# A change to a kernel

A Trainium2 kernel in Tile. Each change is traced through the code before it is run; then its result is given, and at the end why.

## The reference

~~~python
import jax, jax.numpy as jnp
from jax import lax
import numpy as np
D_MODEL = 2048
BATCH = 1
SEQ = 512
DEPTH = 1
HEAD_DIM = 128
N_Q_HEADS = 8
N_KV_HEADS = 2
Q_GROUP = N_Q_HEADS // N_KV_HEADS
ATTN_W = N_Q_HEADS * HEAD_DIM
KV_W = N_KV_HEADS * HEAD_DIM
Q_BLOCK = 128
ROPE_AXIS_DIM = HEAD_DIM // 2
ROPE_THETA = 10000.0
GRID_W = 64
CONV_W = D_MODEL // 2
CONV_K = 3
OFF_Q = 0
OFF_K = OFF_Q + ATTN_W
OFF_V = OFF_K + KV_W
OFF_CH = OFF_V + KV_W
OFF_CB = OFF_CH + CONV_W
OFF_CC = OFF_CB + CONV_W
OFF_GA = OFF_CC + CONV_W
OFF_GC = OFF_GA + D_MODEL
W_IN = OFF_GC + D_MODEL
PEER_HEADS = 8
PEER_N_KEYS = 128
PEER_N_EXPERTS = PEER_N_KEYS * PEER_N_KEYS
PEER_DK = 256
PEER_HALF = PEER_DK // 2
PEER_TOPK = 16
PEER_CHUNK = 128
PLE_DIM = 256
EPS = 1e-6
kernel_name = 'hybrid_gqa_shortconv_peer_encoder_block'
def rms_norm(x, g):
    xf = x.astype(jnp.float32)
    y = xf * lax.rsqrt(jnp.mean(xf * xf, axis=-1, keepdims=True) + EPS)
    return (y * g.astype(jnp.float32)).astype(x.dtype)
def axial_rope_tables(S):
    rows = S // GRID_W
    row = jnp.repeat(jnp.arange(rows, dtype=jnp.int32), GRID_W, total_repeat_length=S)
    col = jnp.tile(jnp.arange(GRID_W, dtype=jnp.int32), rows)
    inv = ROPE_THETA ** (-jnp.arange(0, ROPE_AXIS_DIM, 2, dtype=jnp.float32) / ROPE_AXIS_DIM)
    ang_r = row.astype(jnp.float32)[:, None] * inv[None, :]
    ang_c = col.astype(jnp.float32)[:, None] * inv[None, :]
    ang = jnp.concatenate([ang_r, ang_r, ang_c, ang_c], axis=-1)
    return jnp.cos(ang), jnp.sin(ang)
def apply_rope(x, cos, sin):
    xf = x.astype(jnp.float32)
    xs = xf.reshape(*x.shape[:-1], 2, 2, ROPE_AXIS_DIM // 2)
    rot = jnp.stack([-xs[..., 1, :], xs[..., 0, :]], axis=-2).reshape(x.shape)
    return (xf * cos[None, :, None, :] + rot * sin[None, :, None, :]).astype(x.dtype)
def block_attention(q, k, v):
    B, S = q.shape[0], q.shape[1]
    nblk = S // Q_BLOCK
    qb = q.reshape(B, nblk, Q_BLOCK, N_KV_HEADS, Q_GROUP, HEAD_DIM).transpose(1, 0, 3, 4, 2, 5)
    kt = k.transpose(0, 2, 1, 3)
    vt = v.transpose(0, 2, 1, 3)
    scale = HEAD_DIM ** -0.5
    def one_block(qblk):
        s = jnp.einsum('bkgqd,bksd->bkgqs', qblk, kt).astype(jnp.float32) * scale
        pr = jax.nn.softmax(s, axis=-1).astype(vt.dtype)
        return jnp.einsum('bkgqs,bksd->bkgqd', pr, vt)
    o = lax.map(one_block, qb)
    return o.transpose(1, 0, 4, 2, 3, 5).reshape(B, S, ATTN_W)
def short_conv(u, w):
    return lax.conv_general_dilated(
        u, w[:, None, :].astype(u.dtype), window_strides=(1,), padding=((1, 1),),
        dimension_numbers=('NWC', 'WIO', 'NWC'), feature_group_count=u.shape[-1])
def peer(h, w_q, sub_keys, u, v):
    B, S, D = h.shape
    T = B * S
    hc = h.reshape(T // PEER_CHUNK, PEER_CHUNK, D)
    def one_chunk(xc):
        q = (xc @ w_q).reshape(PEER_CHUNK, PEER_HEADS, 2, PEER_HALF)
        s = jnp.einsum('thpc,hpnc->thpn', q, sub_keys).astype(jnp.float32)
        sv, si = lax.top_k(s, PEER_TOPK)
        cand = (sv[:, :, 0, :, None] + sv[:, :, 1, None, :]).reshape(PEER_CHUNK, PEER_HEADS, PEER_TOPK * PEER_TOPK)
        cidx = (si[:, :, 0, :, None] * PEER_N_KEYS + si[:, :, 1, None, :]).reshape(PEER_CHUNK, PEER_HEADS, PEER_TOPK * PEER_TOPK)
        tv, tpos = lax.top_k(cand, PEER_TOPK)
        eidx = jnp.take_along_axis(cidx, tpos, axis=-1)
        gate = jax.nn.softmax(tv, axis=-1).astype(xc.dtype)
        a = jnp.einsum('td,thkd->thk', xc, u[eidx])
        hid = jax.nn.gelu(a, approximate=False) * gate
        return jnp.einsum('thk,thkd->td', hid, v[eidx])
    return lax.map(one_chunk, hc).reshape(B, S, D)
def setup_inputs(seed: int = 0) -> dict:
    key = jax.random.key(seed)
    ks = jax.random.split(key, 20)
    f32 = jnp.float32
    nrm = lambda k, shape, s: jax.random.normal(k, shape, f32) * s
    gain = lambda k, shape: 1.0 + 0.05 * jax.random.normal(k, shape, f32)
    return {
        'x': nrm(ks[0], (BATCH, SEQ, D_MODEL), 1.0),
        'p': nrm(ks[1], (DEPTH, BATCH, SEQ, PLE_DIM), 1.0),
        'g_mix': gain(ks[2], (DEPTH, D_MODEL)),
        'w_in': nrm(ks[3], (DEPTH, D_MODEL, W_IN), D_MODEL ** -0.5),
        'g_q': gain(ks[4], (DEPTH, HEAD_DIM)),
        'g_k': gain(ks[5], (DEPTH, HEAD_DIM)),
        'conv_w': nrm(ks[6], (DEPTH, CONV_K, CONV_W), CONV_K ** -0.5),
        'w_attn_out': nrm(ks[7], (DEPTH, ATTN_W, D_MODEL), ATTN_W ** -0.5),
        'w_conv_out': nrm(ks[8], (DEPTH, CONV_W, D_MODEL), CONV_W ** -0.5),
        'w_out': nrm(ks[9], (DEPTH, D_MODEL, D_MODEL), D_MODEL ** -0.5),
        'g_ffn': gain(ks[10], (DEPTH, D_MODEL)),
        'w_peer_q': nrm(ks[11], (DEPTH, D_MODEL, PEER_HEADS * PEER_DK), D_MODEL ** -0.5),
        'peer_sub_keys': nrm(ks[12], (DEPTH, PEER_HEADS, 2, PEER_N_KEYS, PEER_HALF), PEER_HALF ** -0.5),
        'peer_u': nrm(ks[13], (DEPTH, PEER_N_EXPERTS, D_MODEL), D_MODEL ** -0.5),
        'peer_v': nrm(ks[14], (DEPTH, PEER_N_EXPERTS, D_MODEL), PEER_HEADS ** -0.5),
        'g_ple': gain(ks[15], (DEPTH, D_MODEL)),
        'w_ple': nrm(ks[16], (DEPTH, PLE_DIM, D_MODEL), PLE_DIM ** -0.5),
        'w_ple_gate': nrm(ks[17], (DEPTH, D_MODEL, D_MODEL), D_MODEL ** -0.5),
    }
def reference(x, p, g_mix, w_in, g_q, g_k, conv_w, w_attn_out, w_conv_out, w_out,
              g_ffn, w_peer_q, peer_sub_keys, peer_u, peer_v, g_ple, w_ple, w_ple_gate):
    B, S, _ = x.shape
    cos, sin = axial_rope_tables(S)
    for i in range(DEPTH):
        h = rms_norm(x, g_mix[i])
        z = h @ w_in[i]
        q = z[..., OFF_Q:OFF_K].reshape(B, S, N_Q_HEADS, HEAD_DIM)
        k = z[..., OFF_K:OFF_V].reshape(B, S, N_KV_HEADS, HEAD_DIM)
        v = z[..., OFF_V:OFF_CH].reshape(B, S, N_KV_HEADS, HEAD_DIM)
        c_h = z[..., OFF_CH:OFF_CB]
        c_b = z[..., OFF_CB:OFF_CC]
        c_c = z[..., OFF_CC:OFF_GA]
        gate_a = z[..., OFF_GA:OFF_GC]
        gate_c = z[..., OFF_GC:W_IN]
        q = apply_rope(rms_norm(q, g_q[i]), cos, sin)
        k = apply_rope(rms_norm(k, g_k[i]), cos, sin)
        y_attn = block_attention(q, k, v) @ w_attn_out[i]
        y_conv = (c_b * short_conv(c_c * c_h, conv_w[i])) @ w_conv_out[i]
        merged = jax.nn.sigmoid(gate_a) * y_attn + jax.nn.sigmoid(gate_c) * y_conv
        x = x + merged @ w_out[i]
        x = x + peer(rms_norm(x, g_ffn[i]), w_peer_q[i], peer_sub_keys[i], peer_u[i], peer_v[i])
        x = x + (p[i] @ w_ple[i]) * jax.nn.sigmoid(rms_norm(x, g_ple[i]) @ w_ple_gate[i])
    return x
_drawn_inputs = setup_inputs
def setup_inputs(seed=0):
    import zlib
    import numpy as np
    out = dict(_drawn_inputs(seed))
    spreads = {}
    factors = {'g_q': 8.0, 'g_k': 7.56, 'g_ple': 6.606}
    for name, (base, spread) in spreads.items():
        noise = np.random.default_rng([zlib.crc32(name.encode()), seed]).standard_normal(out[name].shape)
        drawn = base * np.exp(spread * noise) if base else spread * noise
        out[name] = __import__('jax').numpy.asarray(drawn.astype(out[name].dtype))
    for name, factor in factors.items():
        out[name] = (out[name] * factor).astype(out[name].dtype)
    return out
~~~

## The kernel

This version passes the check below. Parts that the changes do not touch are left out, as marked.

~~~python
from contextlib import ExitStack
import numpy as np
import concourse.bass as bass
import concourse.tile as tile
from concourse import mybir
from concourse._compat import with_exitstack
F32 = mybir.dt.float32
F32R = mybir.dt.float32r
BF16 = mybir.dt.bfloat16
I32 = mybir.dt.int32
U32 = mybir.dt.uint32
AF = mybir.ActivationFunctionType
ALU = mybir.AluOpType
AX = mybir.AxisListType
P = 128
D = 2048
S = 512
NB = S // P
KC = D // P
HD = 128
NQ, NKV = 8, 2
ATTN_W = 1024
KV_W = 256
CONV_W = 1024
OFF_CH = ATTN_W + 2 * KV_W
OFF_CB = OFF_CH + CONV_W
OFF_CC = OFF_CB + CONV_W
OFF_GA = OFF_CC + CONV_W
OFF_GC = OFF_GA + D
W_IN = OFF_GC + D
PH = 8
TOPK = 16
PLE = 256
EPS = 1e-6
GRID_W = 64
NE = 16384
KKY = 2
WSG = 1
BGQ = 2.2
WSR = 8
BGA = 1.0
BGE = 0
LA = 24
BGV = 1.5
WSP = 8
WS0 = 4
BGF = 1.6
EV0 = 2
BG0 = 1.2
BGU = 1.33
BGP = 2.3
WSL = 0
BG1 = 2.2
BG2 = 1.5
BGD = 1.7
STEP = 2.45
VB = 7
WSH = 8
LAGC = 8
AHEAD = 3
NACT = 1
NROWS = 4
@with_exitstack
def block_kernel(ctx: ExitStack, tc: tile.TileContext, a, out):
    nc = tc.nc
    ctx.enter_context(tc.manual_schedule())
    def pool(name, bufs=1, **kw):
        return tc.tile_pool(name=name, bufs=bufs, **kw)
    cp = ctx.enter_context(pool("const"))
    wp = ctx.enter_context(pool("wts", side="right"))
    dp = ctx.enter_context(pool("dram", space=bass.MemoryType.DRAM))
    pp = ctx.enter_context(pool("psum", space=bass.MemoryType.PSUM))
    LOW, HIGH = ("b0", "b1", "b2", "b3"), ("b4", "b5", "b6", "b7")
    highs = ExitStack()
    high = [highs.enter_context(pool("psum_high", space=bass.MemoryType.PSUM))]
    every = [LOW + HIGH]
    banks_used = {}
    def bank(name, group=None):
        group = group or every[0]
# ... lines 80 to 85 stand in the diff
            self.used, self.share, self.turn = 0, 0, 0
        def restart(self, share):
            self.__init__()
            self.done, self.share = 0, share
        def add(self, w, k0, kn, n0, nn, raw=False, tile_of=None):
            self.items.append((w, k0, kn, n0, nn, raw, tile_of))
        def load(self, n=4):
            while self.loaded < len(self.items):
# ... lines 94 to 100 stand in the diff
                else:
                    nc.sync.dma_start(t.rearrange("p (k n) -> p k n", k=kn), src)
                t = t.rearrange("p (k n) -> p k n", k=kn)
                kp = kn if raw else 512 // nn
                first = len(self.parts)
                for k in range(0, kn, kp):
                    self.parts.append((t[:, k:k + kp, :], raw))
                self.halves.append((first, kp, kn))
                self.loaded += 1
        def split(self, upto):
            for i in range(getattr(self, "done", 0), min(upto + 1, len(self.parts))):
                t, raw = self.parts[i]
                if not raw:
                    sh = [P, t.shape[1], t.shape[2]]
                    h = wp.tile(sh, F32R, name="wh", tag="wh", bufs=4)
                    l = wp.tile(sh, F32R, name="wl", tag="wl", bufs=4)
                    nc.scalar.activation(h, t, AF.Copy)
                    self.turn = self.turn % 8 + self.share
                    (nc.gpsimd if self.turn >= 8 else nc.vector).tensor_sub(l, t, h.bitcast(F32))
                    self.parts[i] = ((h, l), raw)
                self.done = i + 1
        def next(self):
            self.load()
            first, kp, kn = self.halves[self.used]
            self.used += 1
            self.load()
            stream = self
            class Piece:
                def __getitem__(self, j):
                    i = first + j // kp
                    stream.split(i + AHEAD)
                    t, raw = stream.parts[i]
                    if raw:
                        return t[:, j % kp, :]
                    return t[0][:, j % kp, :], t[1][:, j % kp, :]
            return Piece()
    class Ring:
        depth = 4 + 2 * NROWS - 1
        def __init__(self):
            self.i = 0
        def __call__(self):
# ... lines 142 to 148 stand in the diff
    def laid(name, kn0, nn0, off=0):
        w = a[name]
        def piece(k0, kn, n0, nn):
            j, n = k0 // kn0, kn // kn0
            assert nn == nn0 and (n0 - off) % nn == 0 and n * kn0 == kn and j * kn0 == k0
            i = (n0 - off) // nn
            if n == 1:
                return w[i, j].rearrange("p (k n) -> p k n", n=nn)
            return w[i, j:j + n].rearrange("g p (k n) -> p g k n", n=nn)
        return piece
    ring = Ring()
    ws = Stream()
    wi = laid("w_in_qkv", 2, 512)
    wic = laid("w_in_conv", 8, P, OFF_CH)
    wif = laid("w_in_gates", 4, 256, OFF_GA)
    w_ao, w_co = laid("w_attn_out", 4, 256), laid("w_conv_out", 4, 256)
    w_o, w_pq = laid("w_out", 2, 512), laid("w_peer_q", 4, 256)
    w_pg, w_pl = laid("w_ple_gate", 2, 512), laid("w_ple", 2, 512)
    def cols_f(w, kt, n0, raw=False, tile_of=None):
        for k0 in range(0, kt, 4):
            ws.add(w, k0, 4, n0, 256, raw, tile_of)
    def cols_t(w, kt, n0):
        for k0 in range(0, kt, 2):
            ws.add(w, k0, 2, n0, 512)
    for first in (True, False):
        for n in range(3 if first else 2):
            cols_t(wi, KC, n * 512)
        for c in range(8):
            for off in (OFF_CH, OFF_CC, OFF_CB):
                for k0 in (0, 8):
                    ws.add(wic, k0, 8, off + P * c, P, first, ring if first else None)
        for p_ in range(8):
            r = ring if first else None
            cols_f(wif, KC, OFF_GA + 256 * p_, False, r)
            cols_f(wif, KC, OFF_GC + 256 * p_, False, r)
            cols_f(w_ao, 8, 256 * p_, False, r)
            cols_f(w_co, 8, 256 * p_, False, r)
        for n in range(4):
            cols_t(w_o, KC, n * 512)
        for h in range(PH):
            cols_f(w_pq, KC, 256 * h, first)
    def mm3(ps, ah, al, bh, bl, first, last):
        nc.tensor.matmul(ps, ah, bh, start=first, stop=False)
        nc.tensor.matmul(ps, ah, bl, start=False, stop=False)
        nc.tensor.matmul(ps, al, bh, start=False, stop=last)
    ident = cp.tile([P, P], F32, name="ident")
    nc.gpsimd.memset(ident, 0.0)
    nc.gpsimd.affine_select(out=ident, in_=ident, compare_op=ALU.not_equal, fill=1.0, base=0,
                            pattern=[[-1, P]], channel_multiplier=1)
    def bcast(src, n):
        return bass.AP(tensor=src.tensor, offset=src.offset, ap=[[0, P], [1, n]])
    def rstd_of(ss, n, scale, dst, tmp_pool, nm):
        v = tmp_pool.tile([P, n], F32, name=nm + "v", tag="nt_v")
        r = tmp_pool.tile([P, n], F32, name=nm + "r", tag="nt_r")
        q = tmp_pool.tile([P, n], F32, name=nm + "q", tag="nt_q")
        nc.vector.tensor_scalar(v, ss, scale, EPS, op0=ALU.mult, op1=ALU.add)
        nc.scalar.activation(r, v, AF.Sqrt)
        nc.vector.reciprocal(r, r)
        nc.vector.tensor_mul(q, r, r)
        nc.vector.tensor_mul(q, q, v)
        nc.vector.tensor_scalar(q, q, -0.5, 1.5, op0=ALU.mult, op1=ALU.add)
        nc.vector.tensor_mul(dst, r, q)
    sm = ctx.enter_context(pool("small"))
    def transposed(src, hT, lT, b, nm):
        get = src if callable(src) else lambda q4: src[:, q4 * 512:(q4 + 1) * 512]
        ahead = [get(0), get(1)]
        late = []
        for q4 in range(4):
            s_ = ahead.pop(0)
            ps = bank(nm, LOW + HIGH[:2])
            for j in range(4):
                nc.tensor.transpose(ps[:, j * P:(j + 1) * P], s_[:, j * P:(j + 1) * P], ident)
            if q4 + 2 < 4:
                ahead.append(get(q4 + 2))
            pv = ps.rearrange("p (j t) -> p j t", t=P)
            hs = hT[:, q4 * 4:q4 * 4 + 4, b * P:(b + 1) * P]
            nc.scalar.activation(hs, pv, AF.Copy)
            late.append((lT[:, q4 * 4:q4 * 4 + 4, b * P:(b + 1) * P], pv, hs))
# ... lines 227 to 231 left out
    def turner(srcs, gain, tile_of, group=None, keep=None):
        scaled = {}
        def scale(q4):
            if q4 < 4:
                cs_ = slice(q4 * 512, (q4 + 1) * 512)
                for i, (x, r, dst, b) in enumerate(srcs):
                    t = scaled[q4, i] = tile_of()
                    nc.vector.scalar_tensor_tensor(t, x[:, cs_], r, gain[:, cs_], op0=ALU.mult, op1=ALU.mult)
                    if keep is not None and i == 0:
                        nc.scalar.activation(keep[:, cs_], t, AF.Copy)
        def turn(q4):
# ... lines 243 to 265 left out
        turn(0)
        return turn
# ... lines 268 to 270 left out
    u_t, v_t = a["peer_u"][0], a["peer_v"][0]
    gd = dp.tile([16, P, P, 16], F32, name="gd")
    gad = dp.tile([LA - LAGC, P, TB], F32, name="gad")
    x1d = dp.tile([2, P, D], F32, name="x1d")
    x2d = dp.tile([P, D], F32, name="x2d")
    idxA, gateA, dots, rsA, gp, x2A = {}, {}, {}, {}, [], {}
    def block_tiles(p_, b):
        idxA[b] = p_.tile([P, P], I32, name=f"idx{b}")
        gateA[b] = p_.tile([P, P], F32, name=f"gateA{b}")
        dots[b] = p_.tile([P, P], F32, name=f"dots{b}")
    def rows(nm="rows"):
        return rp.tile([P, D], F32, name=nm, tag="rows", bufs=NROWS)
    tbufs = [4]
    def tmp(shape, dt=F32, nm="t1"):
        return lt.tile([P] + shape, dt, name=nm, tag="t1", bufs=tbufs[0])
# ... lines 286 to 291 left out
    class Bg:
# ... lines 293 to 296 left out
        def fill(self):
            while self.gens:
                s = getattr(self, "held", None) or next(self.gens[0], None)
                self.held = None
                if s is None:
                    self.gens.pop(0)
                elif self.out + s[0] > NROWS:
                    self.held = s
# ... lines 305 to 333 left out
    def u_steps(b, h):
        if b and h == 0:
            g = []
            def issue_h2():
                g.extend([rows("gffn1"), rows("x1")])
                nc.gpsimd.dma_start(g[0], bcast(a["g_ffn"], D))
# ... lines 340 to 386 left out
    def w_out(srcs, xts, us):
        nb = len(xts)
        ssn = sm.tile([P, nb, 4], F32, name="ssn", tag="ssn")
        for n in range(4):
            pss = [bank("wo") for _ in range(nb)]
            ns = slice(n * 512, (n + 1) * 512)
            for kt in range(8):
                w = ws.next()
                for j in range(2):
                    k = kt * 2 + j
                    for i, (h, l, t0) in enumerate(srcs):
                        mm3(pss[i], h[:, k, t0:t0 + P], l[:, k, t0:t0 + P], w[j][0], w[j][1],
# ... lines 399 to 407 left out
        rstd_of(ssr, nb, 1.0 / D, rs1, sm, "n1")
        return rs1
    def load_gffn(t):
        nc.sync.dma_start(t, bcast(a["g_ffn"], D))
# ... lines 412 to 432 left out
    class Sel:
# ... lines 434 to 438 left out
        def head(self, h, hp):
            nb, tv = self.nb, self.tv
            def t_(shape, dt, n, bufs=1):
                return lt.tile([P, nb] + shape, dt, name=n, tag=n, bufs=bufs)
# ... lines 443 to 496 left out
    def scores(h, psA, psB, sel, blk):
        qA = tmp([256], nm="qa")
        nc.scalar.activation(qA, psA[:, :256], AF.Copy)
        hp = lt.tile([P, sel.nb, 2, P], F32, name="hp", tag="hp", bufs=2)
        if psB:
            qB = lt.tile([P, 2, TB], F32, name="qb", tag="h2B", bufs=6)
# ... lines 503 to 531 left out
    def peer_q(tA, tB, sel, blk, us, before=None):
# ... lines 533 to 579 left out
    x1_0 = fp.tile([P, D], F32, name="x1_0")
# ... lines 581 to 592 left out
    def tokens_by_512(blocks, us=0, also=None, group=None):
        pss = [bank("qkv", group) for _ in blocks]
        for kt in range(8):
            w = ws.next()
            for j in range(2):
                k = kt * 2 + j
                for ps, b in zip(pss, blocks):
                    (xh, xl), t0 = h_of(b)
                    mm3(ps, xh[:, k, t0:t0 + P], xl[:, k, t0:t0 + P], w[j][0], w[j][1], k == 0, k == KC - 1)
# ... lines 602 to 605 left out
    with pool("p0", side="right") as p0:
        gmix = p0.tile([P, D], F32, name="gmix")
        xs = [x1_0] + [rows("x0") for _ in range(NB - 1)]
        for b in range(NB):
            if b:
                nc.sync.dma_start(xs[b], xv[b])
            else:
                for x in range(2):
                    cs_ = slice(x * (D // 2), (x + 1) * (D // 2))
                    nc.sync.dma_start(xs[b][:, cs_], xv[b, :, cs_])
                warm = sm.tile([P, 1], F32, name="warm", tag="rs0", bufs=4)
                nc.scalar.activation(warm, ident[:, :1], AF.Sqrt)
            if b == 0:
                nc.sync.dma_start(gmix, bcast(a["g_mix"], D))
# ... lines 620 to 628 left out
        def rms_x(b):
            sq = p0.tile([P, D], BF16, name="sq0")
            ss = sm.tile([P, 2], F32, name="ss0", bufs=2)
            rs = sm.tile([P, 1], F32, name="rs0", bufs=4)
            n = 2 if b == 0 else 1
            for x in range(n):
                cs_ = slice(x * (D // n), (x + 1) * (D // n))
# ... lines 636 to 638 left out
            rstd_of(ss[:, :1], 1, 1.0 / D, rs, sm, "n0")
            return rs
        def scale_x(b, rs, eng):
# ... lines 642 to 646 left out
            elif eng is nc.gpsimd:
# ... lines 648 to 652 left out
        def turn_x(b, hb):
            (hH, hL), t0 = h_of(b)
            transposed(hb, hH, hL, t0 // P, "tp0")
# ... lines 656 to 701 left out
    def turned(parts, dst):
        ps = bank("qkt", att_banks[0])
        n = len(parts)
        for j, t in enumerate(parts):
# ... lines 706 to 709 left out
    def att_steps(qT, nq):
        with pool("soft", side="right") as sp:
            PT, prev, avq = {}, [], []
            def finish(h, b, pr):
# ... lines 714 to 716 left out
                if b == 0:
                    PT[h] = sp.tile([P, 4, nq * P], F32, name="PT", bufs=2)
# ... lines 719 to 729 left out
            for h in range(NQ):
                for b in range(nq):
# ... lines 732 to 735 left out
                    mx = sm.tile([P, 1], F32, name="mx", bufs=2)
                    sum_ = sm.tile([P, 1], F32, name="sum", bufs=2)
                    pr = sp.tile([P, S], F32, name="pr", bufs=3)
# ... lines 739 to 765 left out
    def conv_steps(x, nt, out_, us):
        no = out_[0].shape[2]
        with pool("cv") as cv:
            for c in range(8):
                got = []
                yield from conv_bank(got, x, nt, "ch", us)
                u = cv.tile([P, nt], F32, name="chs", bufs=2)
# ... lines 773 to 775 left out
                o = cv.tile([P, no], F32, name="cvo", bufs=2)
# ... lines 777 to 791 left out
    def side_by_side(main, other, every, us):
        live = True
        for i, _ in enumerate(main):
            if live and i % every == 0:
                live = next(other, 0) is None
                bg(us)
        while live:
            live = next(other, 0) is None
# ... lines 800 to 831 left out
    ws.share = WSG
# ... lines 833 to 836 left out
    def merged_T():
        for p_, m in prev:
# ... lines 839 to 842 left out
            hs = mA[0][:, 2 * p_:2 * p_ + 2, :]
            nc.scalar.activation(hs, pv, AF.Copy)
            nc.vector.tensor_sub(mA[1][:, 2 * p_:2 * p_ + 2, :], pv, hs.bitcast(F32))
        prev.clear()
    for p_ in range(8):
# ... lines 848 to 864 left out
        prev.append((p_, r["ga"]))
# ... lines 866 to 873 left out
    gp.append(gps.enter_context(pool("psum_rows", space=bass.MemoryType.PSUM)).tile([P, D], F32, name="gp"))
    tA = [lt.tile([P, KC, P], F32, name="tA", tag="tAH")]
    turn = turner([(x1_0, rs[:, 0:1], tA, 0)], gffn, lambda: lt.tile([P, 512], F32, name="h2T", bufs=3),
                  ("b2",), gp[0])
    sel = Sel(1)
    ws.share = WS0
    bg.out = 1
    rest = peer_q(tA, None, sel, 0, BGE, lambda k4: turn(k4 + 1))
    ws.share = WSR
# ... lines 883 to 922 left out
    with pool("mix2") as m2:
        for p_ in range(8):
            sg = {}
            for nm, xh, xl, kt in (("ga", hH, hL, KC), ("gc", hH, hL, KC), ("ya", attnH, attnL, 8),
# ... lines 927 to 930 left out
                    for n in range(2):
                        ns = slice(n * P, (n + 1) * P)
                        for j in range(4):
                            k = k4 * 4 + j
                            mm3(pss[n][:, :TR], w[j][0][:, ns], w[j][1][:, ns], xh[:, k, :], xl[:, k, :],
                                k == 0, k == kt - 1)
                    bg(BG1)
                for n in range(2):
                    ps = pss[n][:, :TR]
                    if nm == "ga":
                        sg[n] = mrg[:, p_ * 2 + n, :]
                        nc.scalar.activation(sg[n], ps, AF.Sigmoid)
                    elif nm == "gc":
                        sg["gc", n] = m2.tile([P, TR], F32, name="sgc", bufs=2)
                        nc.scalar.activation(sg["gc", n], ps, AF.Sigmoid)
                    elif nm == "ya":
                        nc.vector.tensor_mul(sg[n], ps, sg[n])
                    else:
                        g = sg["gc", n]
                        nc.vector.tensor_mul(g, ps, g)
                        nc.vector.tensor_add(sg[n], sg[n], g)
    mixb.close()
    mixs.close()
    acts.close()
    ac = ctx.enter_context(pool("accb"))
    accB = [ac.tile([P, D], F32, name=f"accB{b}") for b in range(2)]
    block_tiles(ac, 1)
    ring = ac.tile([P, 9, TB], F32, name="ring")
    mns = ExitStack()
    mn = mns.enter_context(pool("main"))
    picks = mn.tile([P, 4, TB], F32, name="picks")
    pickT = [picks[:, i, :] for i in range(4)]
    def tB_pair():
        return [mn.tile([P, KC, TB], F32R, name="tB" + s, tag="tB" + s) for s in "HL"]
    lts = ExitStack()
    lta = lts.enter_context(pool("tA"))
    x1_1 = lta.tile([P, D], F32, name="x1_1")
    mA, mB = tA_pair(), tB_pair()
    for c in range(0, KC, 2):
        for dst, t0 in ((mA, 0), (mB, P)):
            t = mrg[:, c:c + 2, t0:t0 + dst[0].shape[2]]
            h = dst[0][:, c:c + 2, :]
            nc.scalar.activation(h, t, AF.Copy)
            nc.vector.tensor_sub(dst[1][:, c:c + 2, :], t, h.bitcast(F32))
    mrs.close()
    tbufs[0] = 3
    lt = lts.enter_context(pool("late", side="right"))
    nc.sync.dma_start(x1_1, xv[1])
    for b in range(2):
        nc.sync.dma_start(accB[b], xv[2 + b])
    gffn = load_gffn(ring[:, :8, :].rearrange("p c t -> p (c t)"))
    keysT = load_keys(lt.tile([P, D], F32, name="keysT", tag="k8"))
    rs = w_out([(mA[0], mA[1], 0), (mB[0], mB[1], 0), (mB[0], mB[1], P)], [x1_1] + accB, BG1)
    nc.sync.dma_start(x1d[1], x1_1)
    tA, tB = tA_pair(), tB_pair()
    rsA[1] = rs[:, 0:1]
    turn = turner([(accB[0], rs[:, 1:2], tB, 0), (accB[1], rs[:, 2:3], tB, 1), (x1_1, rs[:, 0:1], tA, 0)], gffn,
                  lambda: lt.tile([P, 512], F32, name="h2B", tag="h2B", bufs=6))
    for q in range(1, 4):
        turn(q)
    sel = Sel(3)
    ws.share = WSH
    sel_rest = peer_q(tA, tB, sel, 1, BG2)
    dns = ExitStack()
    def prepare():
        nonlocal dn
        yield from sel_rest
        finish_A(1, sel)
        yield 3.0
        for b in range(2):
            ps = bank("pkt", ("b2",))
            for i, t in enumerate((sel.ij[0], sel.ij[1], sel.gate)):
                nc.tensor.transpose(ps[:, i * P:(i + 1) * P], t[:, 1 + b, :], ident)
            for i in range(3):
                nc.scalar.activation(pickT[i][:, b * P:(b + 1) * P], ps[:, i * P:(i + 1) * P], AF.Copy)
        nc.scalar.mul(pickT[3], pickT[0], -1.0)
        lts.close()
# ... lines 1008 to 1014 stand in the diff
            for i in range(NACT):
                nc.scalar.activation(oi[:, i, :], oi[:, i, :], AF.Relu, bias=pickT[2][:, t0 + i:t0 + i + 1],
                                     scale=-4.0)
            nc.vector.tensor_tensor(oj, pickT[1][:, t0:t0 + 4, None].to_broadcast([P, 4, P]),
                                    io128[:, None, :].to_broadcast([P, 4, P]), op=ALU.is_equal)
            for i in range(NACT, 4):
                t = slice(t0 + i, t0 + i + 1)
                (nc.gpsimd if i == NACT else nc.vector).tensor_scalar(
                    oi[:, i, :], io128, pickT[0][:, t], pickT[2][:, t], op0=ALU.is_equal, op1=ALU.mult)
            return oj, oi
        nxt = [one_hots(4 * i) for i in range(3)]
        for tg in range(16):
            st = dn.tile([P, P, 16], F32, name="Gst", tag="G", bufs=2)
            for q in range(4):
                t0 = tg * 16 + q * 4
                oj, oi = nxt.pop(0)
                if t0 + 12 < TB:
                    nxt.append(one_hots(t0 + 12))
                ps = bank("Gp", ("b2", "b3"))
                for i in range(4):
                    nc.tensor.matmul(ps[:, i * P:(i + 1) * P], oj[:, i, :], oi[:, i, :], start=True, stop=True)
                nc.scalar.activation(st[:, :, q * 4:q * 4 + 4].rearrange("p i t -> p t i"),
                                     ps.rearrange("p (t i) -> p t i", t=4), AF.Copy)
                yield 1.3
            nc.scalar.dma_start(gd[tg], st)
    dn = None
    NCH = NE // P
    LAG = LAGC
# ... lines 1043 to 1071 stand in the diff
        (nc.gpsimd if q == 3 or (c < LA and q == 1) else nc.vector).tensor_sub(l, t, h.bitcast(F32))
        uq[c, q] = (h, l)
    def A(c, q, ps):
        h, l = uq.pop((c, q))
        for j in range(4):
            k = q * 4 + j
            mm3(ps, h[:, j, :], l[:, j, :], tB[0][:, k, :], tB[1][:, k, :], k == 0, k == KC - 1)
    def hid_of(c):
        i = c % 2
        if i == 0:
            hidp[c // 2] = [dn.tile([P, 2, TB], F32R, name="hid" + s, tag="hid" + s, bufs=4) for s in "HL"]
        h, l = hidp[c // 2]
        g = gt[c // 8][:, :, c % 8, :]
        if c < SP:
            t = picks[:, c % 4, :]
        else:
            t = ga.pop(c)
        nc.vector.tensor_mul(t.rearrange("p (g t) -> p g t", t=16), t.rearrange("p (g t) -> p g t", t=16), g)
        nc.scalar.activation(h[:, i, :], t, AF.Copy)
        nc.vector.tensor_sub(l[:, i, :], t, h[:, i, :].bitcast(F32))
        if 0 < c < SP - 3:
            load_ga(c + 3)
    def load_ga(c):
        nc.sync.dma_start(picks[:, c % 4, :], gad[c])
    def V(r, q, tb):
        ps = bank("o", ("b2", "b3"))
        ts_ = slice(tb * P, (tb + 1) * P)
# ... lines 1099 to 1109 stand in the diff
    sums = []
    def add_up():
        while sums:
            square(*sums.pop(0))
        while full:
            q, tb, v, last = full.pop()
            o = accB[tb][:, q * 512:(q + 1) * 512]
# ... lines 1117 to 1133 stand in the diff
        nonlocal gple, x2_0, praw, pT
        th = mn.tile([P, 2, D], F32, name="last", tag="tBH")
        tl = mn.tile([P, 2, 2, S], F32R, name="pT", tag="tBL")
        gple, x2_0 = th[:, 0], th[:, 1]
        pT = [tl[:, 0], tl[:, 1]]
        praw = picks.rearrange("p (j c) t -> p j (c t)", j=2)
        nc.sync.dma_start(praw, a["p_cols"].rearrange("p (j t) -> p j t", t=S))
        nc.sync.dma_start(gple, bcast(a["g_ple"], D))
        nc.sync.dma_start(x2_0, x2d)
        spare.extend(picks[:, 2 * i:2 * i + 2].rearrange("p c t -> p (c t)") for i in range(2))
        spare.extend(ring[:, 2 * i:2 * i + 2].rearrange("p c t -> p (c t)") for i in range(4))
        ws.restart(WSP)
        for first in (True, False):
            for n in range(4):
                cols_t(w_pl, 2, n * 512)
            for n in range(4):
                cols_t(w_pg, KC, n * 512)
    gple = x2_0 = praw = pT = None
    spare = []
    prep = prepare()
    only = [False]
    SP = LA - LAG
    def v_step(n):
        d = n // 2
        if n % 2 == 0:
            g = (d + 10) // 8
            if d % 8 == 6 and 1 < g < NCH // 8:
                load_G(g)
# ... lines 1162 to 1172 stand in the diff
        next(prep, None)
    pa, dve = None, 0.0
    for c in range(NCH + LAG):
        if c + 1 < NCH:
            load_u(c + 1)
        if c < NCH:
            pa = bank("a", ("b0", "b1"))[:, :TB]
        if c == LA - 5:
            for _ in prep:
                pass
            for i in range(4):
                load_ga(i)
        if c == LA - 4:
# ... lines 1186 to 1198 stand in the diff
            for n in range(2 * SP):
                v_step(n)
                bg(BGV)
        only[0] = c >= NCH or c == LA - 1
        if c == NCH:
            last_tables()
        if c == NCH + 2:
            ws.load()
            for j in range(2):
                nc.scalar.activation(pT[0][:, j], praw[:, j], AF.Copy)
                nc.gpsimd.tensor_sub(pT[1][:, j], praw[:, j], pT[0][:, j].bitcast(F32))
        if c == NCH + LAG - 1:
            ws.split(3)
        for q in range(4):
            if c < NCH:
                A(c, q, pa)
            if c + 1 < NCH:
                split_u(c + 1, q)
            if c < LA:
                dve += BGD
                while dve > 0:
                    dve -= next(prep, 100.0)
            if q % 2 == 1 and c >= LA:
                v_step(2 * (c - LAG) + q // 2)
            bg((BG0 if c < LA - 5 else BG0 / 3) if c < LA else BGU if c < NCH else BGV / 2)
        if c < NCH:
            t = ring[:, c % 9, :]
            nc.scalar.activation(t, pa, AF.Gelu)
            if c < SP:
                nc.scalar.dma_start(gad[c], t)
            else:
                ga[c] = t
    add_up()
    add_up()
    dns.close()
    ov = out[0].rearrange("(b p) d -> b p d", p=P)
    lps = ExitStack()
    lp = lps.enter_context(pool("ple"))
    x2 = [x2_0, None] + accB
    spare.extend(lp.tile([P, 512], F32, name="kept", bufs=6) for _ in range(6))
    def embed(blocks, ssq, us):
        nb = len(blocks)
        zH, zL = (lp.tile([P, KC, nb * P], F32R, name=nm, tag=nm) for nm in ("zH", "zL"))
        ss = sm.tile([P, nb], F32, name="ss3", tag="ss3")
        rs = sm.tile([P, nb], F32, name="rs3", tag="rs3")
        nc.vector.reduce_sum(ss, ssq, axis=AX.X)
        rstd_of(ss, nb, 1.0 / D, rs, sm, "n3")
        pws, turn = [], None
        for n in range(4):
            w = ws.next()
            ps = [bank("pw", LOW if nb > 1 else HIGH) for _ in blocks]
            for j in range(2):
                for i, b in enumerate(blocks):
                    bs = slice(b * P, (b + 1) * P)
                    mm3(ps[i], pT[0][:, j, bs], pT[1][:, j, bs], w[j][0], w[j][1], j == 0, j == 1)
            if nb > 1:
                pws.append([spare.pop() for _ in blocks])
                for i in range(nb):
                    nc.scalar.activation(pws[n][i], ps[i], AF.Copy)
            else:
                pws.append(ps)
            if n == 1:
                turn = turner([(x2[b], rs[:, i:i + 1], (zH, zL), i) for i, b in enumerate(blocks)], gple,
                              lambda: lp.tile([P, 512], F32, name="h3", tag="h3", bufs=6), LOW)
            if n > 1:
                turn(n - 1)
        turn(3)
        for n in range(4):
            ns = slice(n * 512, (n + 1) * 512)
            gts = [bank("gt", LOW) for _ in blocks]
            for k0 in range(0, KC, 2):
                w = ws.next()
                for j in range(2):
                    k = k0 + j
                    for i in range(nb):
                        bs = slice(i * P, (i + 1) * P)
                        mm3(gts[i], zH[:, k, bs], zL[:, k, bs], *w[j], k == 0, k == KC - 1)
                if n or k0 > 2:
                    bg(us)
            for i, b in enumerate(blocks):
                sg = lp.tile([P, 512], F32, name="sg3", bufs=2)
                nc.scalar.activation(sg, gts[i], AF.Sigmoid)
                nc.vector.tensor_mul(sg, pws[n][i], sg)
                nc.vector.tensor_add(x2[b][:, ns], x2[b][:, ns], sg)
                nc.sync.dma_start(ov[b][:, ns], x2[b][:, ns])
    embed([2, 3, 0], ssq[:, :3], BGP)
    bg.drain()
    gps.close()
    high[0] = ctx.enter_context(pool("psum_last", space=bass.MemoryType.PSUM))
    x2[1] = x2A[1]
    ws.share = WSL
    embed([1], ssq[:, 3:], 0)
    lps.close()
    mns.close()
_INS = ["x", "p", "g_mix", "w_in", "g_q", "g_k", "conv_w", "w_attn_out", "w_conv_out", "w_out",
        "g_ffn", "w_peer_q", "peer_sub_keys", "peer_u", "peer_v", "g_ple", "w_ple", "w_ple_gate"]
_FLAT = {"g_mix", "g_q", "g_k", "g_ffn", "g_ple"}
_PIECES = {"w_attn_out": (4, 256), "w_conv_out": (4, 256), "w_out": (2, 512), "w_peer_q": (4, 256),
           "w_ple": (2, 512), "w_ple_gate": (2, 512)}
def rope_tables():
    half = HD // 2
    pos = np.arange(S)
    inv = (np.float32(10000.0) ** (-np.arange(0, half, 2, dtype=np.float32) / np.float32(half))).astype(np.float32)
    row = (pos // GRID_W).astype(np.float32)[:, None] * inv[None, :]
    col = (pos % GRID_W).astype(np.float32)[:, None] * inv[None, :]
    ang = np.concatenate([row, row, col, col], axis=-1).astype(np.float32)
    sign = np.where((np.arange(HD) // 32) % 2 == 0, -1.0, 1.0).astype(np.float32)
    return np.cos(ang).astype(np.float32), (np.sin(ang) * sign).astype(np.float32)
def columns_first(u):
    u = np.asarray(u).reshape(NE // P, P, KC, P)
    return np.ascontiguousarray(u.transpose(0, 3, 2, 1)).reshape(NE // P, P, D)
def pieces(w, kn, nn):
    w = np.asarray(w)
    k, n = w.shape
    w = w.reshape(k // (kn * P), kn, P, n // nn, nn)
    return np.ascontiguousarray(w.transpose(3, 0, 2, 1, 4)).reshape(n // nn, k // (kn * P), P, kn * nn)
def kernel(**inputs):
    import concourse.bacc as _bacc
    from concourse.bass_utils import run_bass_kernel_spmd as _run
    nc = _bacc.Bacc("TRN2", target_bir_lowering=False, num_devices=1)
    arrays, aps = {}, {}
    def give(name, v):
        v = np.ascontiguousarray(v)
        arrays[f"in_{name}_dram"] = v
        aps[name] = nc.dram_tensor(f"in_{name}_dram", v.shape, mybir.dt.from_np(v.dtype),
                                   kind="ExternalInput").ap()
        if name in _FLAT:
            aps[name] = aps[name][0]
    for name in _INS:
        if name in _PIECES:
            give(name, pieces(inputs[name][0], *_PIECES[name]))
        elif name == "w_in":
            give("w_in_qkv", pieces(inputs[name][0][:, :OFF_CH], 2, 512))
            give("w_in_conv", pieces(inputs[name][0][:, OFF_CH:OFF_GA], 8, P))
            give("w_in_gates", pieces(inputs[name][0][:, OFF_GA:], 4, 256))
        elif name == "p":
            give("p_cols", pieces(np.asarray(inputs[name])[0, 0].T, 2, S)[0, 0])
        elif name == "peer_sub_keys":
            keys = np.asarray(inputs[name])[0].reshape(2 * PH, P, P)
# ... lines 1338 to 1344 stand in the diff
    give("rope_sin", sin)
    out = nc.dram_tensor("out_dram", (1, S, D), F32, kind="ExternalOutput").ap()
    with tile.TileContext(nc) as tc:
        block_kernel(tc, aps, out)
    r = _run(nc, [arrays], core_ids=[0])
    return r.results[0]["out_dram"]
~~~

## The check

Each version is built for the chip and then run in the instruction-level simulator with its race detector on. The run must end, and the outputs must be finite and agree with the reference within bounds. A version can fail by a data race, a semaphore race, a deadlock, NaN or inf, wrong values, a read of memory that it has not written, or a refusal by the build. The simulator fills memory that was never written with NaN and refuses most reads of bytes that still belong to an earlier tile. Tile gives a tile its slot at its first write; tiles of one tag take their slots in the order in which the code first writes them, while other ready work may be reordered; a deadlock over slots is found when the kernel is built.

## Change 1, to the kernel above

~~~diff
--- before.py
+++ after.py
@@ -80,6 +80,11 @@
         i = banks_used[group] = banks_used.get(group, -1) + 1
         tag = group[i % len(group)]
         return (pp if tag in LOW else high[0]).tile([P, 512], F32, name=name, tag=tag, bufs=1)
+    raw = wp.tile([P, 4, 1024], F32, name="wraw")
+    raw_used = [0]
+    def raw_slot():
+        raw_used[0] += 1
+        return raw[:, raw_used[0] % 4]
     class Stream:
         def __init__(self):
             self.items, self.loaded, self.parts, self.halves = [], 0, [], []
@@ -94,7 +99,7 @@
                 w, k0, kn, n0, nn, raw, tile_of = self.items[self.loaded]
                 if self.loaded >= self.used + getattr(tile_of, "depth", n):
                     break
-                t = tile_of() if tile_of else wp.tile([P, kn * nn], F32, name="wraw", tag="wraw", bufs=4)
+                t = tile_of() if tile_of else raw_slot()
                 src = w(k0, kn, n0, nn)
                 if len(src.shape) == 4:
                     nc.sync.dma_start(t.rearrange("p (g k n) -> p g k n", g=src.shape[1], n=nn), src)
@@ -142,7 +147,7 @@
             i = self.i % (4 + 2 * NROWS)
             self.i += 1
             if i < 4:
-                return wp.tile([P, 1024], F32, name="wraw", tag="wraw", bufs=4)
+                return raw_slot()
             if i % 2 == 0:
                 self.t = rows("wring")
             return self.t[:, i % 2 * 1024:(i % 2 + 1) * 1024]
@@ -1008,7 +1013,7 @@
         dn = dns.enter_context(pool("dense"))
         yield 1.0
         def one_hots(t0):
-            oj = dn.tile([P, 4, P], F32, name="oj", tag="vraw", bufs=4)
+            oj = dn.tile([P, 4, P], F32, name="oj", tag="vl" if t0 % 8 else "vh", bufs=VB)
             oi = dn.tile([P, 4, P], F32, name="oi", tag="vh" if t0 % 8 else "vl", bufs=VB)
             for i in range(NACT):
                 nc.scalar.activation(oi[:, i, :], io128, AF.Abs, bias=pickT[3][:, t0 + i:t0 + i + 1])
@@ -1043,29 +1048,28 @@
     uq, ga, hidp, gt = {}, {}, {}, {}
     uraw, vraw, vspl = {}, {}, {}
     def load_u(c):
-        for s in range(2):
-            t = wp.tile([P, D // 2], F32, name="uraw", tag="wraw", bufs=4)
-            nc.sync.dma_start(t, a["peer_u_cols"][c, :, s * 1024:(s + 1) * 1024])
-            uraw[c, s] = t.rearrange("p (k e) -> p k e", e=P)
-    def load_v(p_, q):
-        t = dn.tile([P, 2, 512], F32, name="vraw", tag="vraw", bufs=4)
-        nc.sync.dma_start(t, a["peer_v_tiles"][p_, q].rearrange("p (c d) -> p c d", c=2))
-        vraw[p_, q] = t
-    def split_v(p_, q, parts):
-        t = vraw[p_, q]
+        t = raw[:, c % 2 * 2:c % 2 * 2 + 2].rearrange("p s n -> p (s n)")
+        nc.sync.dma_start(t, a["peer_u_cols"][c])
+        uraw[c] = t.rearrange("p (k e) -> p k e", e=P)
+    def load_v(r, q):
+        t = dn.tile([P, 4, 512], F32, name="vraw", tag="vraw", bufs=2)
+        nc.sync.dma_start(t.rearrange("p c d -> p (c d)"), a["peer_v_tiles"][r, q])
+        vraw[r, q] = t
+    def split_v(r, q, parts):
+        t = vraw[r, q]
         for i in parts:
             h = dn.tile([P, 512], F32R, name="vh", tag="vh", bufs=VB)
             l = dn.tile([P, 512], F32R, name="vl", tag="vl", bufs=VB)
             nc.scalar.activation(h, t[:, i, :], AF.Copy)
-            (nc.vector if only[0] and i else nc.gpsimd).tensor_sub(l, t[:, i, :], h.bitcast(F32))
-            vspl[p_, q, i] = (h, l)
+            (nc.vector if only[0] and i % 2 else nc.gpsimd).tensor_sub(l, t[:, i, :], h.bitcast(F32))
+            vspl[r, q, i] = (h, l)
     def load_G(g8):
         t = dn.tile([P, 16, 8, 16], F32, name="G", tag="G", bufs=2)
         nc.sync.dma_start(t.rearrange("p g i t -> p g (i t)"),
                           gd[:, :, g8 * 8:(g8 + 1) * 8, :].rearrange("g j i t -> j g (i t)"))
         gt[g8] = t
     def split_u(c, q):
-        t = uraw[c, q // 2][:, q % 2 * 4:q % 2 * 4 + 4, :]
+        t = uraw[c][:, q * 4:q * 4 + 4, :]
         h = wp.tile([P, 4, P], F32R, name="uh", tag="wh", bufs=4)
         l = wp.tile([P, 4, P], F32R, name="ul", tag="wl", bufs=4)
         nc.scalar.activation(h, t, AF.Copy)
@@ -1099,11 +1103,11 @@
         for c in range(4):
             h, l = hidp[2 * r + c // 2]
             i = c % 2
-            vh, vl = vspl[2 * r + c // 2, q, i]
+            vh, vl = vspl[r, q, c]
             mm3(ps, h[:, i, ts_], l[:, i, ts_], vh, vl, c == 0, c == 3)
         if tb:
             for c in range(4):
-                del vspl[2 * r + c // 2, q, c % 2]
+                del vspl[r, q, c]
         add_up()
         full.append((q, tb, ps, r == NCH // 4 - 1))
     full = []
@@ -1117,17 +1121,17 @@
             nc.vector.tensor_add(o, v, o)
             if last:
                 sums.append((o, ssq[:, tb, q:q + 1]))
-    vq = [(2 * r + s, q) for r in range(NCH // 4) for q in range(4) for s in range(2)]
+    vq = [(r, q) for r in range(NCH // 4) for q in range(4)]
     vi = [0, 0]
     def v_load(n):
         for _ in range(n):
             if vi[0] < len(vq):
                 load_v(*vq[vi[0]])
                 vi[0] += 1
-    def v_split(parts=(0, 1)):
+    def v_split(parts):
         if vi[1] < len(vq):
             split_v(*vq[vi[1]], parts)
-            if 1 in parts:
+            if 3 in parts:
                 del vraw[vq[vi[1]]]
                 vi[1] += 1
     def last_tables():
@@ -1162,11 +1166,12 @@
             for i in {0: (), 1: (d + 3,), 2: (d + 3,), 3: (d + 3, d + 4)}[d % 4]:
                 if i < NCH:
                     hid_of(i)
-        v_load(1)
-        v_split((0, 1) if n % 2 == 0 else (0,))
+        if n % 2 == 0:
+            v_load(1)
+        v_split((0, 1) if n % 2 == 0 else (2,))
         V(n // 8, n // 2 % 4, n % 2)
         if n % 2:
-            v_split((1,))
+            v_split((3,))
     load_u(0)
     for q in range(4):
         split_u(0, q)
@@ -1186,13 +1191,11 @@
             load_G(0)
         if c == LA - 3:
             load_G(1)
-        if LA - 4 < c < LA:
+        if c in (LA - 3, LA - 2):
             v_load(1)
         if c == LA - 1:
             only[0] = True
-            v_split()
-            v_load(1)
-            v_split()
+            v_split((0, 1, 2, 3))
         if c == LA:
             for i in range(4):
                 hid_of(i)
@@ -1338,7 +1341,7 @@
             give("peer_keys_cols", keys.transpose(2, 0, 1).reshape(P, 2 * PH * P))
         else:
             give(name, np.ascontiguousarray(inputs[name]))
-    give("peer_v_tiles", pieces(inputs["peer_v"][0], 2, 512).transpose(1, 0, 2, 3))
+    give("peer_v_tiles", pieces(inputs["peer_v"][0], 4, 512).transpose(1, 0, 2, 3))
     give("peer_u_cols", columns_first(inputs["peer_u"][0]))
     cos, sin = rope_tables()
     give("rope_cos", cos)
~~~

### Trace

1. The diff, hunk by hunk.
- Hunk 1: a new tile `raw` [P, 4, 1024] F32 in `wp`; `raw_slot()` hands out `raw[:, raw_used[0] % 4]`.
- Hunks 2 and 3: `Stream.load` and `Ring` take `raw_slot()` in place of tag "wraw" tiles.
- Hunk 4: `oj` moves from tag "vraw" to "vl"/"vh", bufs `VB` = 7.
- Hunk 5: `load_u` is one DMA into two quarters of `raw`; `load_v` takes [P, 4, 512] with bufs 2; `split_v` and `split_u` are re-indexed.
- Hunk 6: `V` reads `vspl[r, q, c]`.
- Hunk 7: `vq` holds (r, q); a tile is finished at part 3.
- Hunks 8 and 9: the load and split schedule of v.
- Hunk 10: the host layout of `peer_v_tiles` uses kn = 4.

2. Does the name `raw` still mean the tile where the new code uses it? `Stream.load`, `split`, `add`, `cols_f` and `Piece.__getitem__` bind `raw` as their own local or parameter. `raw_slot` and `load_u` are functions directly in `block_kernel` and close over its `raw`. No printed line rebinds `raw` at that level. Both get the tile.

3. How are accesses to `raw` ordered now? One tile lives for the whole kernel, and Tile draws RAW, WAR and WAW edges from the access history in trace order. A load into a quarter waits for readers traced before it, and readers traced after it see the new bytes. So the question is whether any quarter is reloaded in trace order before the last read of its old item is traced.

4. Plain items, n = 4. `next()` calls `self.load()`, then `self.used += 1`, then `self.load()`. The break is `self.loaded >= self.used + 4`. Call `next()` for item u: used becomes u+1, and loading runs until loaded = u+5, so items up to u+4 are loaded. Item u+4 takes the quarter of item u. With `raw_used` starting at 0: items 0, 1, 2, 3 take quarters 1, 2, 3, 0. The first `next()` loads item 4 into quarter 1 before `Piece()` is returned.

5. Is item u already split by then? For a qkv item, kn = 2, nn = 512, kp = 1, so two parts per item. While item u−1 is read, j = 1 gives i = 2u−1 and `split(i + AHEAD)` covers parts up to 2u+2, that is all of item u. For `cols_f`, kn = 4, nn = 256, kp = 2: two parts, and j = 3 of the earlier item splits three parts further. Middle trips of non-raw items are therefore safe: both ScalarE copy and `tensor_sub` are traced before the reload.

6. The first trip. Item 0 has no earlier item. Unless something calls `ws.split` before the first `next()`, item 4's DMA into quarter 1 is traced before item 0's split. Lines 620 to 628 and 656 to 701 are left out; a pre-split may stand there, as `ws.split(3)` does at `c == NCH + LAG - 1` for the restart. This step stays open.

7. Raw items are read straight from the loaded tile: `if raw: return t[:, j % kp, :]`, with kp = kn. `cols_f(w_pq, KC, 256 * h, first)` adds 8 × 4 = 32 items with raw = True and `tile_of` = None in the first pass, so depth is 4 and each takes `raw_slot()`. Let the first w_pq item be m, in quarter s. `next()` for m loads up to m+4, and m+4 is also a w_pq item. Items m+1, m+2, m+3 take s+1, s+2, s+3, and m+4 takes s. The DMA of m+4 is traced inside `next()`, before the caller can index the Piece. The matmuls of item m are traced after it, so they depend on that DMA and read the weights of m+4.

8. What the wrong bytes are. Item m is head 0, k0 = 0; item m+4 is head 1, k0 = 0. Head h's query for block 0 is formed from head h+1's columns for h = 0 to 6. For head 7 the items m+32 onward are the second pass's `wi` items (k0 = 0, 2, 4, 6, [P, 2, 512]), read as [P, 4, 256]. All are finite weights, written under the name `raw`, so there is no NaN and no foreign-tile read. In the old code m+4 was a fresh tile and its first write waited for the release of m. The body of `peer_q` is left out, but the overwrite is inside `next()` and does not depend on it. The top-k experts of 128 tokens change, on every schedule.

9. The Ring, depth 4 + 8 − 1 = 11, cycle 12. `next()` for item u loads up to u+11, and the ring reuses a place after 12 items, so inside the ring the distance is 12 and item u is spared. At the border, the first ring items take quarters while qkv items are pending. With 24 qkv items, item 24 is tested when loaded = 24: 24 < used + 11. Loading reaches 24 when item 23 is loaded, which needs 23 < used + 4, used = 20. In that same call items 24 to 30 load, 24 to 27 into all four quarters. Items 20 to 23 then sit in those quarters. Splits so far cover parts up to 2·19+2 = 40, so item 19 and the first part of item 20. Items 21, 22, 23 and half of 20 are split after being overwritten by conv weights. That is the third qkv column group (k and v), k tiles 9 to 15: finite and wrong, and met earlier than step 7.

10. `load_u`. Trip c = 0: `load_u(1)` writes quarters 2–3, and `split_u(1, q)` follows. Trip c = 1: `load_u(2)` writes quarters 0–1, whose splits `split_u(0, q)` were traced before the loop. Trip c = 126 loads chunk 127 into 2–3. `ws.load()` at c = NCH+2 comes after the last split. The rearrange "p s n -> p (s n)" covers 2048 contiguous elements against a [P, 2048] source. Sound.

11. v layout. `pieces(peer_v, 4, 512)` is [4, 32, P, 2048], transposed to [32, 4, P, 2048]; slot c of tile (r, q) is chunk 4r+c, which matches `hidp[2*r + c//2]` at i = c % 2.

12. v schedule. Tiles 0 and 1 load at LA−3 and LA−2; tile 0 is split whole at LA−1. Step n = 0 loads tile 2 into tile 0's freed slot, splits parts 0, 1 of tile 1, and runs V on tile 0. Step n = 1 splits part 2, runs V with tb = 1, then part 3. Live "vh" tiles peak at 4 + 3 = 7 = VB, and part 3 follows the V that frees four. Last: n = 254, 255 use tile 127, split at n = 252, 253; both guards then stop.

13. `oj` tags. Each `one_hots` takes one "vh" and one "vl" tile of 2048 bytes; four calls are live at most, 4 ≤ 7. "vraw" is 2 × 8 KiB, the same 16 KiB as 4 × 4 KiB; `raw` is 16 KiB like the four old slots.

14. Weighing. Steps 10 to 13 close. Steps 9 and 7 show reloads traced ahead of reads on one tile, ordered by Tile and so no race, with finite contents. Step 9 is met first and step 7 confirms; both hold on every schedule. `tc.manual_schedule()` and the tile's access tracking leave a small chance of a different report. The forecast is a run that ends with finite values far from the reference.

Verdict before the run: it gives wrong values (chance of passing: 4 in 100).

### Result

The version gave wrong values.

~~~text
output 0 (1, 512, 2048): relative error 5.803e-01 (under 2e-2 is asked for); farthest at (0, 173, 1697): -0.25464296340942383 for 5.023045063018799
~~~

## Trying a fix

Steps 9 and 7 found it. Reloads of `raw` quarters traced before their reads change k, v and the PEER queries, which gives the finite 5.803e-01 against 2e-2. `Stream.load` must hold back a quarter until its previous item has been read, ring items included.

~~~diff
--- before.py
+++ after.py
@@ -89,4 +89,5 @@
         def __init__(self):
             self.items, self.loaded, self.parts, self.halves = [], 0, [], []
+            self.slots = []
             self.used, self.share, self.turn = 0, 0, 0
         def restart(self, share):
@@ -100,4 +101,8 @@
                 if self.loaded >= self.used + getattr(tile_of, "depth", n):
                     break
+                if getattr(tile_of, "i", 0) % (4 + 2 * NROWS) < 4:
+                    if len(self.slots) >= 4 and self.slots[-4] >= self.used - 1:
+                        break
+                    self.slots.append(self.loaded)
                 t = tile_of() if tile_of else raw_slot()
                 src = w(k0, kn, n0, nn)
~~~

`next()` for item u now reloads at most the quarter of item u-1, whose reads are already traced; plain items reach u+3, always enough for the next call. The first ring items wait likewise, and `restart` clears `slots`. No space is added. The risk is a left-out caller that holds two pieces at once, or row loads shifted at the border between plain and ring items. Both look unlikely, so a pass is expected. Chance of passing: 85 in 100.

The patched version passed the check.

The run confirms that holding back quarters in `Stream.load` is enough for this check; neither overwrite was tested alone, and the patched version was not run on a chip. The patch cures the fault: where a caller reads each piece before it asks for the next, each reload of a quarter by `Stream.load` is now traced after the reads of the stream item that it replaces. Plain items give up one item of look-ahead, u+3 in place of u+4, even where the old item is already split. The doubt about callers that hold two pieces rested on left-out lines.

## Why change 1 failed

The rule comes from the code. All four quarters belong to one tile, `raw`, so a read gets the bytes of the last write traced before it, and `raw_slot()` hands out a quarter without asking whether its reads are traced. Before the change each load that now takes a quarter took a fresh "wraw" tile, whose first write waited for a released slot.

A chip would be harmed too, since the program itself orders the overwrite before the reads.

The trace in hindsight. Step 9 decided it; its counts hold (24 items, `used` = 20, parts up to 40, k tiles 9 to 15). Step 7's second fault follows from the code too, and the patched version closes it with the same test on `slots`.

The result settles step 14's doubt: no race or foreign read was reported, and the values are finite and wrong. It does not settle step 6, where a first split may stand in left-out lines; the patched version guards that trip either way, since item 4 waits until item 0 has been read.

Step 10 assumed that the left-out `peer_q` leaves no stream item unread in `raw` when `load_u(0)` writes it; the patch does not guard that place, and the pass fits the assumption.

To carry over. When rotating tagged tiles are replaced by hand-picked slices of one long-lived tile, check for every load that all reads of the slice's previous item are traced before it. Run the count for items read without a split and at each border where the look-ahead depth changes.
